# A change to a kernel

A Trainium2 kernel in Tile. Each change is traced through the code before it is run; then its result is given, and at the end why.

## The inputs

From the reference program:

~~~python
D_MODEL = 2048
BATCH = 1
SEQ = 256
DEPTH = 2
HEAD_DIM = 128
ATTN_WIDTH = D_MODEL // 2
N_Q_HEADS = ATTN_WIDTH // HEAD_DIM
N_KV_HEADS = max(1, N_Q_HEADS // 4)
GQA_GROUP = N_Q_HEADS // N_KV_HEADS
KV_WIDTH = N_KV_HEADS * HEAD_DIM
WINDOW = 128
BLOCK = 128
GMLP_WIDTH = D_MODEL - ATTN_WIDTH
GMLP_HEAD_DIM = 128
N_GMLP_HEADS = GMLP_WIDTH // GMLP_HEAD_DIM
CHUNK = 128
IN_WIDTH = ATTN_WIDTH + 2 * KV_WIDTH + 2 * GMLP_WIDTH
D_FF = 5632
CONV_WIDTH = 3
ROPE_THETA = 10000.0
EPS = 1e-6
MASK_VALUE = -1e30
kernel_name = "hybrid_window_gqa_sgu_convffn_encoder"
_drawn_inputs = setup_inputs
def setup_inputs(seed: int = 0) -> dict:
    key = jax.random.key(seed)
    ks = jax.random.split(key, 20)
    f32 = jnp.float32
    nrm = lambda k, shape, scale: jax.random.normal(k, shape, f32) * scale
    res_scale = (2.0 * DEPTH) ** -0.5
    return {
        "x": jax.random.normal(ks[0], (BATCH, SEQ, D_MODEL), f32),
        "norm1_g": 1.0 + nrm(ks[1], (DEPTH, D_MODEL), 0.02),
        "w_in": nrm(ks[2], (DEPTH, D_MODEL, IN_WIDTH), D_MODEL ** -0.5),
        "q_norm_g": 1.0 + nrm(ks[3], (DEPTH, HEAD_DIM), 0.02),
        "k_norm_g": 1.0 + nrm(ks[4], (DEPTH, HEAD_DIM), 0.02),
        "sink": nrm(ks[5], (DEPTH, N_Q_HEADS), 0.5),
        "sgu_ln_g": 1.0 + nrm(ks[6], (DEPTH, GMLP_WIDTH), 0.02),
        "sgu_ln_b": nrm(ks[7], (DEPTH, GMLP_WIDTH), 0.02),
        "w_s": nrm(ks[8], (DEPTH, N_GMLP_HEADS, CHUNK, CHUNK), 0.5 * CHUNK ** -0.5),
        "b_s": 1.0 + nrm(ks[9], (DEPTH, N_GMLP_HEADS, CHUNK), 0.02),
        "attn_out_g": 1.0 + nrm(ks[10], (DEPTH, ATTN_WIDTH), 0.02),
        "sgu_out_g": 1.0 + nrm(ks[11], (DEPTH, GMLP_WIDTH), 0.02),
        "w_o": nrm(ks[12], (DEPTH, D_MODEL, D_MODEL), D_MODEL ** -0.5 * res_scale),
        "norm2_g": 1.0 + nrm(ks[13], (DEPTH, D_MODEL), 0.02),
        "w_up": nrm(ks[14], (DEPTH, D_MODEL, 2 * D_FF), D_MODEL ** -0.5),
        "conv_w": nrm(ks[15], (DEPTH, CONV_WIDTH, 2 * D_FF), CONV_WIDTH ** -0.5),
        "conv_b": nrm(ks[16], (DEPTH, 2 * D_FF), 0.01),
        "w_down": nrm(ks[17], (DEPTH, D_FF, D_MODEL), D_FF ** -0.5 * res_scale),
    }
def setup_inputs(seed=0):
    import zlib
    import numpy as np
    out = dict(_drawn_inputs(seed))
    spreads = {}
    factors = {'norm1_g': 3.239,
     'q_norm_g': 8.0,
     'k_norm_g': 8.0,
     'sink': 8.0,
     'sgu_ln_g': 8.0,
     'sgu_ln_b': 8.0,
     'b_s': 7.399,
     'attn_out_g': 6.052,
     'sgu_out_g': 6.297,
     'norm2_g': 5.563,
     'conv_b': 8.0}
    for name, (base, spread) in spreads.items():
        noise = np.random.default_rng([zlib.crc32(name.encode()), seed]).standard_normal(out[name].shape)
        drawn = base * np.exp(spread * noise) if base else spread * noise
        out[name] = __import__('jax').numpy.asarray(drawn.astype(out[name].dtype))
    for name, factor in factors.items():
        out[name] = (out[name] * factor).astype(out[name].dtype)
    return out
~~~

## The kernel

This version passes the check below. Parts that the changes do not touch are left out, as marked.

~~~python
from contextlib import ExitStack
import concourse.bass as bass
import concourse.tile as tile
from concourse import mybir
from concourse.masks import make_identity
from concourse._compat import with_exitstack
F32 = mybir.dt.float32
F32R = mybir.dt.float32r
U16 = mybir.dt.uint16
AF = mybir.ActivationFunctionType
ALU = mybir.AluOpType
AX = mybir.AxisListType
P = 128
D = 2048
SEQ = 256
DEPTH = 2
DFF = 5632
HD = 128
NQ = 8
EPS = 1e-6
MASKED = -1e30
LOWEST = -3e38
NK = D // P
NF = DFF // P
W = 512
KB = 4
UW = 256
UB = 8
AHEAD = 100000
WARM = 10
C_N1, C_AG, C_SG, C_N2, C_CW = 0, 16, 24, 32, 48
N_COL = 48 + 4 * 2 * NF
R_QG, R_KG, R_SINK, R_LG, R_LB, R_BS = 0, 128, 256, 264, 264 + 1024, 264 + 2048
@with_exitstack
def encoder(ctx: ExitStack, tc: tile.TileContext, xT, x, w_in, w_gu, w_o, w_up, w_down, wsT, pcol, prow, rope, out):
    nc = tc.nc
    pool = lambda name, bufs, **kw: ctx.enter_context(tc.tile_pool(name=name, bufs=bufs, **kw))
    const = pool("const", 1)
    lay = pool("lay", 2)
    slots = pool("slots", 43)
    rowp = pool("rowp", 4)
    evp = pool("evp", 4)
    rawp = pool("rawp", 3)
    hip = pool("hip", 4)
    lop = pool("lop", 4)
    scr = pool("scr", 4)
    small = pool("small", 2)
    mmp = pool("mmp", 3, space=bass.MemoryType.PSUM)
    tpp = pool("tpp", 2, space=bass.MemoryType.PSUM)
    def sl(shape, dt=F32):
        return slots.tile(shape, dt, tag="sl", name="sl")
    def row(tag):
        return rowp.tile([P, W], F32, tag=tag, name=tag)
    def ev():
        return evp.tile([P, 2, SEQ], F32, tag="ev", name="ev")
    def sc(shape):
        return scr.tile(shape, F32, tag="sc", name="sc")
    def st(shape, tag):
        return small.tile(shape, F32, tag=tag, name=tag)
    def mm():
        return mmp.tile([P, 2, W], F32, tag="mm", name="mm")
    def tp(shape):
        return tpp.tile(shape, F32, tag="tp", name="tp")
    xr = const.tile([P, 2, D], F32, tag="xr", name="xr")
    def urgent():
        return tc.high_priority(offset=AHEAD)
    def load_first(dst, src):
        tc.keep_in_program_order(nc.sync.dma_start(dst, src))
    with urgent():
        pc = lay.tile([P, N_COL], F32, tag="pc", name="pc")
        nc.scalar.dma_start(pc[:, :C_CW], pcol[0, :, :C_CW])
    ones = const.tile([P, P], F32, tag="ones", name="ones")
    with urgent():
        nc.vector.memset(ones, 1.0)
        warm = tp([P, P])
        for _ in range(WARM):
            nc.tensor.matmul(warm, ones, ones, start=True, stop=True)
        xs = [sl([P, 2, SEQ]) for _ in range(2)]
        first_raws = [rawp.tile([P, 4 * W], F32, tag="raw", name="raw") for _ in range(2)]
        for k in range(KB):
            load_first(xs[k // 2][:, k % 2, :], xT[:, k, :])
            load_first(first_raws[0][:, k * W : (k + 1) * W], w_in[0, 2, :, k * W : (k + 1) * W])
        for k in range(KB):
            load_first(first_raws[1][:, k * W : (k + 1) * W], w_in[0, 0, :, k * W : (k + 1) * W])
    mhalf = const.tile([P, 8], F32, tag="mhalf", name="mhalf")
    nc.scalar.activation(mhalf, ones[:, :8], AF.Copy, scale=-0.5)
    def lo_part(lo, part, hi):
        nc.vector.tensor_tensor(out=lo, in0=part, in1=hi.bitcast(F32), op=ALU.subtract)
    def split_weights(src, loaded=None, later=None, step=2 * W):
        n = src.shape[-1]
        with urgent():
            raw = loaded
            if raw is None:
                raw = rawp.tile([P, 4 * W], F32, tag="raw", name="raw")
                nc.sync.dma_start(raw[:, :n], src)
            his, los = [], []
            for h in range(0, n, 2 * W):
                hi = hip.tile([P, 2 * W], F32R, tag="hi", name="hi")
                lo = lop.tile([P, 2 * W], F32R, tag="lo", name="lo") if later is None else None
                for a in range(0, 2 * W, step):
                    part = raw[:, h + a : h + a + step]
                    cs = slice(a, a + step)
                    nc.scalar.activation(hi[:, cs], part, AF.Copy)
                    if later is None:
                        lo_part(lo[:, cs], part, hi[:, cs])
                    else:
                        later.append((part, hi[:, cs]))
                his.append(hi)
                los.append(lo)
        return his, los
    def split_later(later):
        los = []
        with urgent():
            for part, hi in later:
                lo = lop.tile([P, 2 * W], F32R, tag="lo", name="lo")
                lo_part(lo, part, hi)
                los.append(lo)
        return los
    def latest(engine=mybir.EngineType.PE):
        return next(i for i in reversed(nc.cur_bb.bb.instructions) if i.engine == engine)
    waiting = []
    def let_in():
        for step in waiting[:]:
            waiting.remove(step)
            with tc.issue_after(latest()), urgent():
                step()
    def rows_by_cols(ps, acts, src, first, last, raw=None, apart=False):
        his, los = split_weights(src, raw, None, 2 * W if raw is None else W)
        def product(m, kk, part):
            cs = slice(kk % 2 * W, (kk % 2 + 1) * W)
            w = (his if part < 2 else los)[kk // 2][:, cs]
            nc.tensor.matmul(
                ps[m], acts[kk][:, part % 2, m * P : (m + 1) * P], w,
                start=first and kk == 0 and part == 0, stop=last and kk == KB - 1 and part == 2,
            )
        if apart:
            for m in range(2):
                for kk in range(KB):
                    for part in range(3):
                        product(m, kk, part)
            return
        for kk in range(KB):
            for m in range(2):
                product(m, kk, 0)
                product(m, kk, 1)
            for m in range(2):
                product(m, kk, 2)
            if kk == 1:
                let_in()
    def take(steps):
        for step in steps:
            with tc.issue_after(latest()):
                step()
    def unit(acts, w, steps=()):
        ps = mm()
        his, los = [], []
        for b in range(0, NK, UB):
            h, lo = split_weights(w[:, b * UW : (b + UB) * UW])
            his += h
            los += lo
        def tile_of(tiles, k, i):
            c = k % KB * UW + i * P
            return tiles[k // KB][:, c : c + P]
        for k in range(NK):
            for i in range(2):
                x1 = acts[k].rearrange("p a b -> p (a b)")
                nc.tensor.matmul(ps[:, i, :], tile_of(his, k, i), x1, start=k == 0, stop=False)
            if k == 5:
                let_in()
        for i in range(2):
            for k in range(NK):
                nc.tensor.matmul(
                    ps[:, i, :SEQ], tile_of(los, k, i), acts[k][:, 0, :], start=False, stop=k == NK - 1
                )
                if i == 0 and k == 1:
                    take(steps)
        return ps
    def pair(acts, ws):
        pss, his, los, later = [mm(), mm()], [], [], []
        for n, w in enumerate(ws):
            hs = []
            for b in range(0, len(acts), UB):
                h, lo = split_weights(w[:, b * UW : (b + UB) * UW], later=later if n else None)
                hs += h
                los += lo if n == 0 else []
            for k in range(len(acts)):
                for i in range(2):
                    c = k % KB * UW + i * P
                    x1 = acts[k].rearrange("p a b -> p (a b)")
                    nc.tensor.matmul(pss[n][:, i, :], hs[k // KB][:, c : c + P], x1, start=k == 0, stop=False)
        for n in range(2):
            los = split_later(later) if n else los
            for k in range(len(acts)):
                for i in range(2):
                    c = k % KB * UW + i * P
                    nc.tensor.matmul(
                        pss[n][:, i, :SEQ], los[k // KB][:, c : c + P], acts[k][:, 0, :], start=False, stop=k == len(acts) - 1
                    )
        return pss
    def opening(acts, ws, last_step):
        pss = [mm(), mm()]
        for b0, b1 in ((0, 2), (2, 3), (3, 4)):
            w0, w1 = b0 * KB * UW, b1 * KB * UW
            if b1 - b0 == 2:
                tiles = [split_weights(w[:, w0:w1]) for w in ws]
            else:
                with urgent():
                    raw = rawp.tile([P, 4 * W], F32, tag="raw", name="raw")
                    for n, w in enumerate(ws):
                        nc.sync.dma_start(raw[:, n * 2 * W : (n + 1) * 2 * W], w[:, w0:w1])
                his, los = split_weights(raw, raw)
                tiles = [([his[n]], [los[n]]) for n in range(2)]
            for n in range(2):
                for part in range(2):
                    if b1 == 4 and n == 0 and part:
                        last_step()
                    if part or b1 == 3:
                        let_in()
                    for k in range(b0 * KB, b1 * KB):
                        w = tiles[n][part][k // KB - b0]
                        for i in range(2):
                            wb = w[:, k % KB * UW + i * P : k % KB * UW + (i + 1) * P]
                            if part:
                                nc.tensor.matmul(
                                    pss[n][:, i, :SEQ], wb, acts[k][:, 0, :], start=False, stop=k == NK - 1
                                )
                            else:
                                x1 = acts[k].rearrange("p a b -> p (a b)")
                                nc.tensor.matmul(pss[n][:, i, :], wb, x1, start=k == 0, stop=False)
        return pss
    def joined(ps):
        with urgent():
            rest = ev()
            nc.scalar.copy(rest, ps[:, :, SEQ:])
            s = ev()
            nc.vector.tensor_tensor(out=s, in0=ps[:, :, :SEQ], in1=rest, op=ALU.add)
        return s
    def split_act(src, g):
        t = sl([P, 2, SEQ], F32R)
        nc.scalar.activation(t[:, 0, :], src, AF.Copy, scale=g)
        nc.vector.scalar_tensor_tensor(
            out=t[:, 1, :], in0=src, scalar=g, in1=t[:, 0, :].bitcast(F32), op0=ALU.mult, op1=ALU.subtract
        )
        return t
    def split_plain(src):
        t = sl([P, 2, SEQ], F32R)
        nc.scalar.activation(t[:, 0, :], src, AF.Copy)
        nc.vector.tensor_tensor(out=t[:, 1, :], in0=src, in1=t[:, 0, :].bitcast(F32), op=ALU.subtract)
        return t
    def parts(src, shape):
        hi, lo = sl(shape, F32R), sl(shape, F32R)
        nc.scalar.activation(hi, src, AF.Copy)
        nc.vector.tensor_tensor(out=lo, in0=src, in1=hi.bitcast(F32), op=ALU.subtract)
        return hi, lo
    def matmul3(out, a, b, start=True, stop=True):
        nc.tensor.matmul(out, a[0], b[0], start=start, stop=False)
        nc.tensor.matmul(out, a[0], b[1], start=False, stop=False)
        nc.tensor.matmul(out, a[1], b[0], start=False, stop=stop)
    def add_squares(acc, src, first):
        if first:
            nc.scalar.activation(acc, src, AF.Square)
        else:
            junk = sc([P, 2, SEQ])
            nc.scalar.activation(junk, src, AF.Square)
            nc.vector.tensor_tensor(out=acc, in0=acc, in1=junk, op=ALU.add)
    def inv_rms(sums, n, tag, width, r=None):
        v = st([P, width], tag + "v")
        nc.vector.tensor_scalar(v, sums, 1.0 / n, EPS, op0=ALU.mult, op1=ALU.add)
        r = st([P, width], tag + "r") if r is None else r
        nc.gpsimd.tensor_tensor(out=r, in0=v, in1=mhalf[:, :width], op=ALU.pow)
        return r
    def inv_rms_cols(acc, n, tag):
        nc.vector.tensor_tensor(out=acc[:, 0, :], in0=acc[:, 0, :], in1=acc[:, 1, :], op=ALU.add)
        got = st([P, 2], tag + "r")
        def turned():
            t = tp([P, 2, P])
            for m in range(2):
                nc.tensor.transpose(t[:, m, :], acc[:, 0, m * P : (m + 1) * P], ident)
            v = st([P, 2], tag + "s")
            nc.vector.tensor_reduce(out=v, in_=t, axis=AX.X, op=ALU.add)
            inv_rms(v, n, tag, 2, got)
        waiting.append(turned)
        return got
    def sum_squares(ssq, c, by_vector=False):
        for m in range(2):
            junk = sc([P, W])
            rows = xr[:, m, c * W : (c + 1) * W]
            if by_vector:
                nc.vector.tensor_tensor_reduce(
                    out=junk, in0=rows, in1=rows, scale=1.0, scalar=0.0,
                    op0=ALU.mult, op1=ALU.add, accum_out=ssq[:, m, c : c + 1],
                )
            else:
                nc.scalar.activation(junk, rows, AF.Square, accum_out=ssq[:, m, c : c + 1])
    def inv_rms_rows(ssq, tag):
        v = st([P, 2], tag + "s")
        nc.vector.tensor_reduce(out=v, in_=ssq, axis=AX.X, op=ALU.add)
        return inv_rms(v, D, tag, 2)
    def as_rows(r):
        rb = lay.tile([P, SEQ], F32, tag="rb", name="rb")
        def turned():
            t = tp([P, SEQ])
            for m in range(2):
                nc.tensor.transpose(t[:, m * P : (m + 1) * P], r[:, m : m + 1].to_broadcast([P, P]), ident)
            nc.scalar.copy(rb, t)
        waiting.append(turned)
        return rb
    def layer_params(l, eng):
        pc = lay.tile([P, N_COL], F32, tag="pc", name="pc")
        eng.dma_start(pc[:, :C_CW], pcol[l, :, :C_CW])
        return pc
    def layer_params_rest(l, pc, eng):
        qk = lay.tile([P, 264], F32, tag="qk", name="qk")
        eng.dma_start(qk, prow[l : l + 1, 0:264].partition_broadcast(P))
        eng.dma_start(pc[:, C_CW:], pcol[l, :, C_CW:])
        return qk
    def rope_tables(qk, ropes):
# ... lines 318 to 330 left out
        nsink = lay.tile([P, NQ], F32, tag="nsink", name="nsink")
        nc.vector.tensor_scalar_mul(nsink, qk[:, R_SINK : R_SINK + NQ], -1.0)
        return tabs, nsink
    def gating_tables(l):
        ws = [sl([P, 4, P]) for _ in range(2)]
        for i in range(2):
            nc.sync.dma_start(ws[i], wsT[l, :, 4 * i : 4 * i + 4, :])
        rows = []
        for r0 in (R_LG, R_LB, R_BS):
            for i in range(2):
                t = sl([P, W])
                nc.sync.dma_start(t, prow[l : l + 1, r0 + i * W : r0 + (i + 1) * W].partition_broadcast(P))
                rows.append(t)
        return ws, rows
    def apart(srcs):
        halves = []
        for src in srcs:
            h = sl([P, 2, 2 * P], U16)
            nc.scalar.copy(h, src.bitcast(U16).rearrange("p (n b) -> p b n", b=2))
            halves.append(h)
        return halves
    def sent(halves):
        tall = sl([P, 4, SEQ], U16)
        for m in range(2):
            nc.sync.dma_start_transpose(tall[:, :, m * P : (m + 1) * P], halves[m].rearrange("p b n -> p (b n)"))
        return tall
    def together(tall):
        t = sl([P, 2, SEQ])
        words = t.rearrange("p a b -> p (a b)").bitcast(U16).rearrange("p (n b) -> p b n", b=2)
        nc.scalar.copy(words, tall.rearrange("p (b a) n -> p b (a n)", b=2))
        return t
    def rotate(rows, m, nh, tab):
# ... lines 363 to 368 left out
        for lo, hi in ((0, 64), (64, 0)):
            nc.vector.tensor_tensor(
                out=b[:, :, lo : lo + 64],
                in0=v[:, :, hi : hi + 64],
                in1=tab[:, 1, m, lo : lo + 64].unsqueeze(1).to_broadcast([P, nh, 64]),
                op=ALU.mult,
            )
        nc.vector.tensor_tensor(out=a, in0=a, in1=b, op=ALU.add)
        return a
    def head_squares(rows, nh, ms):
        sq = sc([P, nh * HD])
        nc.scalar.activation(sq, rows, AF.Square)
        nc.vector.tensor_reduce(out=ms, in_=sq.rearrange("p (h d) -> p h d", d=HD), axis=AX.X, op=ALU.add)
    def gained(tiles, g0, pc):
        return [split_act(t[:, i, :], pc[:, g0 + 2 * j + i : g0 + 2 * j + i + 1]) for j, t in enumerate(tiles) for i in range(2)]
    def attend(g, ps, r, kT, v, tab, qk, nsink, acc, pc, outs):
        ms = st([P, 2, 4], "qms")
        rot = []
        for m in range(2):
            q = row("q")
            with urgent():
                nc.scalar.activation(q, ps[:, m, :], AF.Copy, scale=r[:, m : m + 1])
            head_squares(q, 4, ms[:, m, :])
            rot.append(rotate(q, m, 4, tab))
        qr = inv_rms(ms.rearrange("p a b -> p (a b)"), HD, "q", 8)
        qs = st([P, 8], "qs")
        nc.vector.tensor_scalar_mul(qs, qr, HD**-0.5)
        rows = [rot[m].rearrange("p h d -> p (h d)") for m in range(2)]
        halves = [apart([rows[m][:, h : h + 2 * HD] for m in range(2)]) for h in (0, 2 * HD)]
        yield
        talls = [sent(h) for h in halves]
# ... lines 400 to 467 left out
    ident = const.tile([P, P], F32, tag="ident", name="ident")
    make_identity(nc, ident)
    mask = const.tile([P, 2, SEQ], F32, tag="mask", name="mask")
# ... lines 471 to 480 left out
    hT = []
    def next_rows(c, gain, pcs, far=False):
        halves = [sl([P, 2, 2, SEQ], U16) for _ in range(2)]
        with urgent():
            for m in range(2):
                words = xr[:, m, c * W : (c + 1) * W].bitcast(U16)
                nc.scalar.copy(halves[m], words.rearrange("p (j n b) -> p j b n", j=2, b=2))
        tall = [sl([P, 4, SEQ], U16) for _ in range(2)]
        def asked():
            for j in range(2):
                for m in range(2):
                    half = halves[m][:, j, :, :].rearrange("p b n -> p (b n)")
                    nc.sync.dma_start_transpose(tall[j][:, :, m * P : (m + 1) * P], half)
            waiting.append(joined_halves if far else lambda: waiting.append(joined_halves))
        def joined_halves():
            for j in range(2):
                t = sl([P, 2, SEQ])
                words = t.rearrange("p a b -> p (a b)").bitcast(U16).rearrange("p (n b) -> p b n", b=2)
                nc.scalar.copy(words, tall[j].rearrange("p (b a) n -> p b (a n)", b=2))
                for i in range(2):
                    g = gain + 2 * (2 * c + j) + i
                    hT.append(split_act(t[:, i, :], pcs[:, g : g + 1]))
        waiting.append(asked)
    def first_rows(b):
        with urgent():
            for j in (2 * b, 2 * b + 1):
                if b:
                    t = sl([P, 2, SEQ])
                    nc.sync.dma_start(t, xT[:, 2 * j : 2 * j + 2, :])
                else:
                    t = xs[j]
                for i in range(2):
                    c = C_N1 + 2 * j + i
                    hT.append(split_act(t[:, i, :], pc[:, c : c + 1]))
    def residual(ps, c, r=None):
        with urgent():
            for m in range(2):
                to = xr[:, m, c * W : (c + 1) * W]
                if r is None:
                    nc.vector.tensor_tensor(out=to, in0=ps[m], in1=to, op=ALU.add)
                else:
                    nc.vector.scalar_tensor_tensor(
                        out=to, in0=ps[m], scalar=r[:, m : m + 1], in1=to, op0=ALU.mult, op1=ALU.add
                    )
    ssq = st([P, 2, 4], "ssq")
    NB = NK // KB
    for l in range(DEPTH):
        pc, qk = params
        acts = hT
        def in_rows(ps, c, b):
            src = w_in[l, c, :, b * KB * W : (b + 1) * KB * W]
            raw = first_raws.pop(0) if l == 0 and first_raws else None
            rows_by_cols(ps, acts[b * KB : b * KB + KB], src, b == 0, b == NB - 1, raw)
        psk, psq = mm(), mm()
        for b in range(NB):
            if l == 0:
                first_rows(b)
                with tc.issue_after(latest(mybir.EngineType.Activation)):
                    if b == 1:
                        ropes = const.tile([P, 2, 2, HD], F32, tag="ropes", name="ropes")
# ... lines 541 to 581 left out
        def sent_keys():
            ktall.append(sent(khalves))
        def turned_keys():
            kT.extend(parts(together(ktall[0]), [P, 2, SEQ]))
        def chunk(c, steps):
            t = mm()
            ps = [t[:, m, :] for m in range(2)]
            for b in range(NB):
                in_rows(ps, c, b)
                take(steps[b])
            return t
        def group_steps(g, ps):
            it = attend(g, ps, r1, kT, vs, tabs[0], qk, nsink, acca, pc, atts)
            return lambda: next(it)
        first = group_steps(0, psq)
        first()
        ps = chunk(1, [[sent_keys], [turned_keys, first], [], [first]] if l else [[], [], [sent_keys, first], [turned_keys]])
        r1b = as_rows(r1)
        second = group_steps(1, ps)
        second()
        ws, lrows = gating_tables(l)
        vn = []
        stats = st([P, 2, 2, 6], "bns")
        for i in range(2):
            if l:
                between = [[[first], [first], [], [first]], [[first, second], [first], [second, first], [second]]]
            else:
                between = [[[first], [first], [first], [second]], [[second], [], [first], [first]]]
            ps = chunk(3 + i, between[i])
            for m in range(2):
                t = row("vn")
                with urgent():
                    nc.scalar.activation(t, ps[:, m, :], AF.Copy, scale=r1[:, m : m + 1])
                nc.scalar.activation(t, t, AF.Gelu_apprx_tanh)
                nc.vector.bn_stats(out=stats[:, m, i, :], in_=t)
                vn.append(t)
        mv = st([P, 2, 2], "mv")
        for m in range(2):
# ... lines 620 to 623 left out
        nc.gpsimd.tensor_tensor(out=rstd, in0=var, in1=mhalf[:, :2], op=ALU.pow)
        r1b2 = r1b.unsqueeze(1).to_broadcast([P, 2, SEQ])
        sg, fs = [], []
        def gated(u, mid, end):
            s = joined(unit(acts, w_gu[l, u], mid))
            take(end)
            with urgent():
                nc.vector.tensor_tensor(out=s, in0=s, in1=r1b2, op=ALU.mult)
                t = sl([P, 2, SEQ])
                nc.scalar.activation(t, s, AF.Gelu_apprx_tanh)
            sg.append(t)
# ... lines 635 to 652 left out
        def normal(i):
            for m in range(2):
                t = vn[2 * i + m]
                nc.vector.tensor_scalar(t, t, mv[:, m, 0:1], rstd[:, m : m + 1], op0=ALU.subtract, op1=ALU.mult)
                nc.vector.tensor_tensor(out=t, in0=t, in1=lrows[i], op=ALU.mult)
                nc.vector.tensor_tensor(out=t, in0=t, in1=lrows[2 + i], op=ALU.add)
        accs = sl([P, 2, SEQ])
        def gate(u):
            with urgent():
                nc.vector.tensor_tensor(out=sg[u], in0=sg[u], in1=fs[u], op=ALU.mult)
                add_squares(accs, sg[u], u == 0)
# ... lines 664 to 670 left out
        else:
# ... lines 672 to 676 left out
            gated(3, [second, lambda: spatial(1)], [second, lambda: spatial(2)])
        waiting.append(lambda: spatial(3))
        gates = []
        hT = []
        ssq = st([P, 2, 4], "ssq")
        def out_rows(half, c, r):
            t = mm()
            ps = [t[:, m, :] for m in range(2)]
            for b in range(2):
                src = w_o[l, c, :, (half * 2 + b) * KB * W : (half * 2 + b + 1) * KB * W]
                rows_by_cols(ps, (atts, gates)[half][b * KB : b * KB + KB], src, b == 0, b == 1)
            residual(ps, c, r)
# ... lines 689 to 704 left out
        more = l + 1 < DEPTH
# ... lines 706 to 708 left out
        def convolved(ps, ch):
# ... lines 710 to 712 left out
            for i in range(2):
                col = lambda j: pc[:, C_CW + j * 2 * NF + ch + i : C_CW + j * 2 * NF + ch + i + 1]
                nc.scalar.activation(t[:, i, :], s[:, i, :], AF.Identity, bias=col(3), scale=col(1))
                nc.vector.scalar_tensor_tensor(
                    out=t[:, i, 1:], in0=s[:, i, : SEQ - 1], scalar=col(0), in1=t[:, i, 1:], op0=ALU.mult, op1=ALU.add
                )
                nc.vector.scalar_tensor_tensor(
                    out=t[:, i, : SEQ - 1], in0=s[:, i, 1:], scalar=col(2), in1=t[:, i, : SEQ - 1], op0=ALU.mult, op1=ALU.add
                )
            return t
        for f0, f1 in ((0, 24), (24, NF)):
            ys = []
            for f in range(f0, f1, 2):
                y = sl([P, 2, SEQ])
                if f == 0:
                    factor = lambda: r2b2.append(as_rows(inv_rms_rows(ssq, "y")).unsqueeze(1).to_broadcast([P, 2, SEQ]))
                    ps, ps2 = opening(acts2, [w_up[l, 0], w_up[l, NF // 2]], factor)
                else:
                    ps, ps2 = pair(acts2, [w_up[l, f // 2], w_up[l, (NF + f) // 2]])
                nc.scalar.activation(y, convolved(ps, f), AF.Silu)
                t = convolved(ps2, NF + f)
                nc.vector.tensor_tensor(out=y, in0=y, in1=t, op=ALU.mult)
                for i in range(2):
                    ys.append(split_plain(y[:, i, :]))
            last = f1 == NF
            if last and more:
                hT = []
                ssq = st([P, 2, 4], "ssq")
            for c in range(4):
                end = last and not more and c == 3
                ps = [tp([P, W]) for _ in range(2)] if end else (lambda t: [t[:, m, :] for m in range(2)])(mm())
                for k in range(f0, f1, KB):
                    src = w_down[l, c, :, k * W : (k + KB) * W]
                    rows_by_cols(ps, ys[k - f0 : k - f0 + KB], src, k == f0, k + KB == f1, None, end and k + KB == f1)
                if not (last and not more):
                    residual(ps, c)
                    if last:
                        next_rows(c, C_N1, params[0], c < 3)
                        sum_squares(ssq, c)
                    continue
                for m in range(2):
                    step = W // 2 if end and m else W
                    for a in range(0, W, step):
                        to = xr[:, m, c * W + a : c * W + a + step]
                        with urgent():
                            nc.vector.tensor_tensor(out=to, in0=ps[m][:, a : a + step], in1=to, op=ALU.add)
                        (nc.scalar if end and a else nc.sync).dma_start(out[:, m, c * W + a : c * W + a + step], to)
def kernel(x, norm1_g, w_in, q_norm_g, k_norm_g, sink, sgu_ln_g, sgu_ln_b, w_s, b_s,
           attn_out_g, sgu_out_g, w_o, norm2_g, w_up, conv_w, conv_b, w_down):
    import numpy as np
    import concourse.bacc as bacc
    from concourse.bass_utils import run_bass_kernel_spmd
    a = lambda v: np.asarray(v)
    L = DEPTH
    def blocks(w, n):
        w = w.reshape(L, -1, P, w.shape[2] // n, n).transpose(0, 3, 2, 1, 4)
        return np.ascontiguousarray(w.reshape(L, w.shape[1], P, -1))
    def cols(v):
        return a(v).reshape(L, -1, P).transpose(0, 2, 1)
    wi = a(w_in)
    NG = 3 * W
    xf = a(x).reshape(SEQ, D)
    arrays = {
        "xT": np.ascontiguousarray(xf.T.reshape(NK, P, SEQ).transpose(1, 0, 2)),
        "x": np.ascontiguousarray(xf.reshape(2, P, D).transpose(1, 0, 2)),
        "w_in": blocks(np.concatenate([wi[:, :, :NG], wi[:, :, NG + D // 2 :]], axis=2), W),
        "w_gu": blocks(wi[:, :, NG : NG + D // 2], UW),
        "w_o": blocks(a(w_o), W),
        "w_up": blocks(a(w_up), UW),
        "w_down": blocks(a(w_down), W),
        "wsT": np.ascontiguousarray(a(w_s).transpose(0, 3, 1, 2)),
        "pcol": np.ascontiguousarray(
            np.concatenate(
                [cols(norm1_g), cols(attn_out_g), cols(sgu_out_g), cols(norm2_g), cols(conv_w), cols(conv_b)], axis=2
            )
        ),
        "prow": np.ascontiguousarray(
            np.concatenate(
                [a(q_norm_g), a(k_norm_g), a(sink), a(sgu_ln_g), a(sgu_ln_b), a(b_s).reshape(L, -1)], axis=1
            )
        ),
    }
    freq = (10000.0 ** (-np.arange(0, HD, 2, dtype=np.float64) / HD)).astype(np.float32)
    ang = (np.arange(SEQ, dtype=np.float32)[:, None] * freq[None, :]).astype(np.float64)
    cos, sin = np.cos(ang).astype(np.float32), np.sin(ang).astype(np.float32)
    rope = np.stack([np.concatenate([cos, cos], 1), np.concatenate([-sin, sin], 1)])
    arrays["rope"] = np.ascontiguousarray(rope.reshape(2, 2, P, HD).transpose(2, 0, 1, 3))
    nc = bacc.Bacc("TRN2", target_bir_lowering=False, num_devices=1)
    args = [
        nc.dram_tensor(f"in_{n}", v.shape, mybir.dt.from_np(v.dtype), kind="ExternalInput").ap() for n, v in arrays.items()
    ]
    out = nc.dram_tensor("out_x", (P, 2, D), F32, kind="ExternalOutput").ap()
    with tile.TileContext(nc) as tc:
        encoder(tc, *args, out)
    r = run_bass_kernel_spmd(nc, [{f"in_{n}": v for n, v in arrays.items()}], core_ids=[0])
    return np.ascontiguousarray(np.asarray(r.results[0]["out_x"]).transpose(1, 0, 2)).reshape(x.shape)
~~~

## The check

Each version is built for the chip and then run in the instruction-level simulator with its race detector on. The run must end, and the outputs must be finite and agree with the reference within bounds. A version can fail by a data race, a semaphore race, a deadlock, NaN or inf, wrong values, a read of memory that it has not written, or a refusal by the build. The simulator fills memory that was never written with NaN and refuses most reads of bytes that still belong to an earlier tile. Tile gives a tile its slot at its first write; tiles of one tag take their slots in the order in which the code first writes them, while other ready work may be reordered; a deadlock over slots is found when the kernel is built. The race detector takes semaphore waits and drains, with what follows from them, as order. Queue order serves between TensorE's matmuls and transposes, except in the row-tile case below; on another engine it does not order a compute instruction's write after an earlier compute instruction's read, whatever the distance. It also counts as data races, when nothing orders them, two engines on one PSUM bank and 32-partition quadrant, reads included; two matmuls from different row tiles of one tiling mode into one bank and quadrant; and two Pool instructions in which different Q7 cores both read or both write the same 16 partitions, the cores being counted from each operand's start partition. A wait on an engine's compute instruction covers its earlier compute instructions. Most reads of SBUF or PSUM bytes last written under another tensor's name are refused, padding included.

## Change 1, to the kernel above

~~~diff
--- before.py
+++ after.py
@@ -28,6 +28,23 @@
 UB = 8
 AHEAD = 100000
 WARM = 10
+HALVES = ((0, 22), (22, NF))
+FAST = (4, 10, 16)
+def down_blocks(fast, pair, f0, f1):
+    c = (2 * pair, 2 * pair + 1)
+    if not fast:
+        return [((n,), tuple(range(k, min(k + KB, f1))), False) for n in c for k in range(f0, f1, KB)]
+    plain = [k for k in range(f0, f1) if k - f0 - (k - f0) % 2 not in FAST]
+    out = []
+    for i in range(0, len(plain), KB):
+        ks = tuple(plain[i : i + KB])
+        out.append(((c[0],), ks, False))
+        if i // KB < len(FAST):
+            out.append((c, (f0 + FAST[i // KB], f0 + FAST[i // KB] + 1), True))
+        out.append(((c[1],), ks, False))
+    return out
+def is_fast(half, pair):
+    return half == 0 or pair == 0
 C_N1, C_AG, C_SG, C_N2, C_CW = 0, 16, 24, 32, 48
 N_COL = 48 + 4 * 2 * NF
 R_QG, R_KG, R_SINK, R_LG, R_LB, R_BS = 0, 128, 256, 264, 264 + 1024, 264 + 2048
@@ -37,20 +54,20 @@
     pool = lambda name, bufs, **kw: ctx.enter_context(tc.tile_pool(name=name, bufs=bufs, **kw))
     const = pool("const", 1)
     lay = pool("lay", 2)
-    slots = pool("slots", 43)
-    rowp = pool("rowp", 4)
+    slots = pool("slots", 48)
     evp = pool("evp", 4)
     rawp = pool("rawp", 3)
-    hip = pool("hip", 4)
-    lop = pool("lop", 4)
+    hip = pool("hip", 3)
+    lop = pool("lop", 3)
+    sump = pool("sump", 1)
     scr = pool("scr", 4)
     small = pool("small", 2)
     mmp = pool("mmp", 3, space=bass.MemoryType.PSUM)
     tpp = pool("tpp", 2, space=bass.MemoryType.PSUM)
     def sl(shape, dt=F32):
         return slots.tile(shape, dt, tag="sl", name="sl")
-    def row(tag):
-        return rowp.tile([P, W], F32, tag=tag, name=tag)
+    def row():
+        return sl([P, W])
     def ev():
         return evp.tile([P, 2, SEQ], F32, tag="ev", name="ev")
     def sc(shape):
@@ -86,34 +103,35 @@
     nc.scalar.activation(mhalf, ones[:, :8], AF.Copy, scale=-0.5)
     def lo_part(lo, part, hi):
         nc.vector.tensor_tensor(out=lo, in0=part, in1=hi.bitcast(F32), op=ALU.subtract)
-    def split_weights(src, loaded=None, later=None, step=2 * W):
+    def hi_tile():
+        return hip.tile([P, 4 * W], F32R, tag="hi", name="hi")
+    def lo_tile():
+        return lop.tile([P, 4 * W], F32R, tag="lo", name="lo")
+    def raw_tile():
+        return rawp.tile([P, 4 * W], F32, tag="raw", name="raw")
+    def split_weights(src, loaded=None, later=None, step=4 * W):
         n = src.shape[-1]
         with urgent():
             raw = loaded
             if raw is None:
-                raw = rawp.tile([P, 4 * W], F32, tag="raw", name="raw")
+                raw = raw_tile()
                 nc.sync.dma_start(raw[:, :n], src)
-            his, los = [], []
-            for h in range(0, n, 2 * W):
-                hi = hip.tile([P, 2 * W], F32R, tag="hi", name="hi")
-                lo = lop.tile([P, 2 * W], F32R, tag="lo", name="lo") if later is None else None
-                for a in range(0, 2 * W, step):
-                    part = raw[:, h + a : h + a + step]
-                    cs = slice(a, a + step)
-                    nc.scalar.activation(hi[:, cs], part, AF.Copy)
-                    if later is None:
-                        lo_part(lo[:, cs], part, hi[:, cs])
-                    else:
-                        later.append((part, hi[:, cs]))
-                his.append(hi)
-                los.append(lo)
-        return his, los
+            hi = hi_tile()
+            lo = lo_tile() if later is None else None
+            for a in range(0, n, step):
+                cs = slice(a, a + step)
+                nc.scalar.activation(hi[:, cs], raw[:, cs], AF.Copy)
+                if later is None:
+                    lo_part(lo[:, cs], raw[:, cs], hi[:, cs])
+            if later is not None:
+                later.append((raw[:, :n], hi[:, :n]))
+        return hi, lo
     def split_later(later):
         los = []
         with urgent():
             for part, hi in later:
-                lo = lop.tile([P, 2 * W], F32R, tag="lo", name="lo")
-                lo_part(lo, part, hi)
+                lo = lo_tile()
+                lo_part(lo[:, : part.shape[-1]], part, hi)
                 los.append(lo)
         return los
     def latest(engine=mybir.EngineType.PE):
@@ -125,10 +143,9 @@
             with tc.issue_after(latest()), urgent():
                 step()
     def rows_by_cols(ps, acts, src, first, last, raw=None, apart=False):
-        his, los = split_weights(src, raw, None, 2 * W if raw is None else W)
+        hi, lo = split_weights(src, raw, None, 4 * W if raw is None else W)
         def product(m, kk, part):
-            cs = slice(kk % 2 * W, (kk % 2 + 1) * W)
-            w = (his if part < 2 else los)[kk // 2][:, cs]
+            w = (hi if part < 2 else lo)[:, kk * W : (kk + 1) * W]
             nc.tensor.matmul(
                 ps[m], acts[kk][:, part % 2, m * P : (m + 1) * P], w,
                 start=first and kk == 0 and part == 0, stop=last and kk == KB - 1 and part == 2,
@@ -147,6 +164,89 @@
                 product(m, kk, 2)
             if kk == 1:
                 let_in()
+    def direct(ps, acts, src, fresh, done, apart=False):
+        hi, lo = split_weights(src)
+        def product(m, kk, part):
+            w = (hi if part < 2 else lo)[:, kk * W : (kk + 1) * W]
+            first = m not in fresh
+            fresh.add(m)
+            nc.tensor.matmul(
+                ps[m], acts[kk][:, part % 2, m * P : (m + 1) * P], w,
+                start=first, stop=done and kk == len(acts) - 1 and part == 2,
+            )
+        if apart:
+            for m in range(2):
+                for kk in range(len(acts)):
+                    for part in range(3):
+                        product(m, kk, part)
+            return
+        for kk in range(len(acts)):
+            for m in range(2):
+                product(m, kk, 0)
+                product(m, kk, 1)
+            for m in range(2):
+                product(m, kk, 2)
+            if kk == 1:
+                let_in()
+    def mixed(y):
+        t = y.rearrange("p a (m t) -> p (a m) t", t=P)
+        e = sl([P, 4, P])
+        a21 = t[:, 1:2, :].to_broadcast([P, 2, P])
+        nc.vector.tensor_tensor(out=e[:, 0:2, :], in0=a21, in1=t[:, 0:4:3, :], op=ALU.subtract)
+        nc.vector.tensor_tensor(out=e[:, 2, :], in0=t[:, 0, :], in1=e[:, 1, :], op=ALU.subtract)
+        nc.vector.tensor_tensor(out=e[:, 3, :], in0=t[:, 2, :], in1=e[:, 2, :], op=ALU.subtract)
+        return parts(e.rearrange("p a t -> p (a t)"), [P, W])
+    def seven(left, right, more, acts, mix, src, used_left, used_right, first, last):
+        with urgent():
+            raw = raw_tile()
+            nc.sync.dma_start(raw, src)
+            hi, lo, his, los = hi_tile(), lo_tile(), hi_tile(), lo_tile()
+            sums = sump.tile([P, 4 * W], F32, tag="sums", name="sums")
+            nc.scalar.activation(hi[:, : 3 * W], raw[:, : 3 * W], AF.Copy)
+            b = raw.rearrange("p (g c) -> p g c", c=W)
+            s = sums.rearrange("p (g c) -> p g c", c=W)
+            b12 = b[:, 3:4, :].to_broadcast([P, 2, W])
+            nc.vector.tensor_tensor(out=s[:, 0:2, :], in0=b12, in1=b[:, 0:3:2, :], op=ALU.add)
+            nc.vector.tensor_tensor(out=s[:, 2, :], in0=s[:, 0, :], in1=b[:, 2, :], op=ALU.add)
+            nc.vector.tensor_tensor(out=s[:, 3, :], in0=s[:, 2, :], in1=b[:, 1, :], op=ALU.add)
+            nc.scalar.activation(his, sums, AF.Copy)
+            lo_part(lo[:, : 3 * W], raw[:, : 3 * W], hi[:, : 3 * W])
+            lo_part(los, sums, his)
+        def own(kk, m):
+            return [acts[kk][:, j, m * P : (m + 1) * P] for j in range(2)]
+        def mix_of(j):
+            return [t[:, j * P : (j + 1) * P] for t in mix]
+        used_more = set() if first else set(range(4))
+        for ps, used, m, a, w, g in (
+            (left, used_left, 0, own(1, 0), (hi, lo), 1),
+            (right, used_right, 0, mix_of(3), (hi, lo), 2),
+            (more, used_more, 0, own(0, 0), (hi, lo), 0),
+            (more, used_more, 1, mix_of(2), (his, los), 2),
+            (more, used_more, 2, mix_of(1), (his, los), 0),
+            (more, used_more, 3, mix_of(0), (his, los), 1),
+            (left, used_left, 1, own(1, 1), (his, los), 3),
+        ):
+            cs = slice(g * W, (g + 1) * W)
+            new = m not in used
+            used.add(m)
+            nc.tensor.matmul(ps[m], a[0], w[0][:, cs], start=new, stop=False)
+            nc.tensor.matmul(ps[m], a[1], w[0][:, cs], start=False, stop=False)
+            nc.tensor.matmul(ps[m], a[0], w[1][:, cs], start=False, stop=ps is more and last)
+    def seven_out(more, c):
+        t, v, r = ev(), ev(), ev()
+        t, v, r = [a.rearrange("p a b -> p (a b)") for a in (t, v, r)]
+        l, h = slice(c * W, (c + 1) * W), slice((c + 1) * W, (c + 2) * W)
+        with urgent():
+            nc.scalar.copy(t, more[0])
+            nc.vector.tensor_tensor(out=v, in0=t, in1=more[1], op=ALU.subtract)
+            nc.vector.tensor_tensor(out=r, in0=more[2], in1=v, op=ALU.subtract)
+            nc.vector.tensor_tensor(out=xr[:, 1, l], in0=xr[:, 1, l], in1=more[3], op=ALU.subtract)
+            nc.vector.tensor_tensor(out=xr[:, 1, h], in0=xr[:, 1, h], in1=more[3], op=ALU.add)
+        nc.vector.tensor_tensor(out=xr[:, 0, l], in0=xr[:, 0, l], in1=t, op=ALU.add)
+        nc.vector.tensor_tensor(out=xr[:, 1, l], in0=xr[:, 1, l], in1=v, op=ALU.add)
+        nc.vector.tensor_tensor(
+            out=xr[:, :, h], in0=xr[:, :, h], in1=r.unsqueeze(1).to_broadcast([P, 2, W]), op=ALU.add
+        )
     def take(steps):
         for step in steps:
             with tc.issue_after(latest()):
@@ -156,11 +256,11 @@
         his, los = [], []
         for b in range(0, NK, UB):
             h, lo = split_weights(w[:, b * UW : (b + UB) * UW])
-            his += h
-            los += lo
+            his.append(h)
+            los.append(lo)
         def tile_of(tiles, k, i):
-            c = k % KB * UW + i * P
-            return tiles[k // KB][:, c : c + P]
+            c = k % UB * UW + i * P
+            return tiles[k // UB][:, c : c + P]
         for k in range(NK):
             for i in range(2):
                 x1 = acts[k].rearrange("p a b -> p (a b)")
@@ -181,20 +281,21 @@
             hs = []
             for b in range(0, len(acts), UB):
                 h, lo = split_weights(w[:, b * UW : (b + UB) * UW], later=later if n else None)
-                hs += h
-                los += lo if n == 0 else []
+                hs.append(h)
+                if n == 0:
+                    los.append(lo)
             for k in range(len(acts)):
                 for i in range(2):
-                    c = k % KB * UW + i * P
+                    c = k % UB * UW + i * P
                     x1 = acts[k].rearrange("p a b -> p (a b)")
-                    nc.tensor.matmul(pss[n][:, i, :], hs[k // KB][:, c : c + P], x1, start=k == 0, stop=False)
+                    nc.tensor.matmul(pss[n][:, i, :], hs[k // UB][:, c : c + P], x1, start=k == 0, stop=False)
         for n in range(2):
             los = split_later(later) if n else los
             for k in range(len(acts)):
                 for i in range(2):
-                    c = k % KB * UW + i * P
+                    c = k % UB * UW + i * P
                     nc.tensor.matmul(
-                        pss[n][:, i, :SEQ], los[k // KB][:, c : c + P], acts[k][:, 0, :], start=False, stop=k == len(acts) - 1
+                        pss[n][:, i, :SEQ], los[k // UB][:, c : c + P], acts[k][:, 0, :], start=False, stop=k == len(acts) - 1
                     )
         return pss
     def opening(acts, ws, last_step):
@@ -205,11 +306,11 @@
                 tiles = [split_weights(w[:, w0:w1]) for w in ws]
             else:
                 with urgent():
-                    raw = rawp.tile([P, 4 * W], F32, tag="raw", name="raw")
+                    raw = raw_tile()
                     for n, w in enumerate(ws):
                         nc.sync.dma_start(raw[:, n * 2 * W : (n + 1) * 2 * W], w[:, w0:w1])
-                his, los = split_weights(raw, raw)
-                tiles = [([his[n]], [los[n]]) for n in range(2)]
+                both = split_weights(raw, raw)
+                tiles = [[t[:, n * 2 * W : (n + 1) * 2 * W] for t in both] for n in range(2)]
             for n in range(2):
                 for part in range(2):
                     if b1 == 4 and n == 0 and part:
@@ -217,9 +318,9 @@
                     if part or b1 == 3:
                         let_in()
                     for k in range(b0 * KB, b1 * KB):
-                        w = tiles[n][part][k // KB - b0]
+                        w = tiles[n][part]
                         for i in range(2):
-                            wb = w[:, k % KB * UW + i * P : k % KB * UW + (i + 1) * P]
+                            wb = w[:, (k - b0 * KB) * UW + i * P : (k - b0 * KB) * UW + (i + 1) * P]
                             if part:
                                 nc.tensor.matmul(
                                     pss[n][:, i, :SEQ], wb, acts[k][:, 0, :], start=False, stop=k == NK - 1
@@ -385,7 +486,7 @@
         ms = st([P, 2, 4], "qms")
         rot = []
         for m in range(2):
-            q = row("q")
+            q = row()
             with urgent():
                 nc.scalar.activation(q, ps[:, m, :], AF.Copy, scale=r[:, m : m + 1])
             head_squares(q, 4, ms[:, m, :])
@@ -609,7 +710,7 @@
                 between = [[[first], [first], [first], [second]], [[second], [], [first], [first]]]
             ps = chunk(3 + i, between[i])
             for m in range(2):
-                t = row("vn")
+                t = row()
                 with urgent():
                     nc.scalar.activation(t, ps[:, m, :], AF.Copy, scale=r1[:, m : m + 1])
                 nc.scalar.activation(t, t, AF.Gelu_apprx_tanh)
@@ -720,8 +821,9 @@
                     out=t[:, i, : SEQ - 1], in0=s[:, i, 1:], scalar=col(2), in1=t[:, i, : SEQ - 1], op0=ALU.mult, op1=ALU.add
                 )
             return t
-        for f0, f1 in ((0, 24), (24, NF)):
-            ys = []
+        w_at = 0
+        for half, (f0, f1) in enumerate(HALVES):
+            ys, mixes = [], {}
             for f in range(f0, f1, 2):
                 y = sl([P, 2, SEQ])
                 if f == 0:
@@ -734,22 +836,19 @@
                 nc.vector.tensor_tensor(out=y, in0=y, in1=t, op=ALU.mult)
                 for i in range(2):
                     ys.append(split_plain(y[:, i, :]))
+                if f - f0 in FAST:
+                    mixes[f - f0] = mixed(y)
             last = f1 == NF
             if last and more:
                 hT = []
                 ssq = st([P, 2, 4], "ssq")
-            for c in range(4):
-                end = last and not more and c == 3
-                ps = [tp([P, W]) for _ in range(2)] if end else (lambda t: [t[:, m, :] for m in range(2)])(mm())
-                for k in range(f0, f1, KB):
-                    src = w_down[l, c, :, k * W : (k + KB) * W]
-                    rows_by_cols(ps, ys[k - f0 : k - f0 + KB], src, k == f0, k + KB == f1, None, end and k + KB == f1)
+            def done(c, ps, end):
                 if not (last and not more):
                     residual(ps, c)
                     if last:
                         next_rows(c, C_N1, params[0], c < 3)
                         sum_squares(ssq, c)
-                    continue
+                    return
                 for m in range(2):
                     step = W // 2 if end and m else W
                     for a in range(0, W, step):
@@ -757,6 +856,38 @@
                         with urgent():
                             nc.vector.tensor_tensor(out=to, in0=ps[m][:, a : a + step], in1=to, op=ALU.add)
                         (nc.scalar if end and a else nc.sync).dma_start(out[:, m, c * W + a : c * W + a + step], to)
+            for group in range(2):
+                fast = is_fast(half, group)
+                blocks = down_blocks(fast, group, f0, f1)
+                sums, fresh = {}, {}
+                n_fast = 0
+                for n, (cs, ks, sevenfold) in enumerate(blocks):
+                    end = last and not more and cs[0] == 3
+                    for c in cs:
+                        if c not in sums:
+                            t = None if end else mm()
+                            sums[c] = [tp([P, W]) for _ in range(2)] if end else [t[:, m, :] for m in range(2)]
+                            fresh[c] = set()
+                    src = w_down[l, :, w_at : w_at + len(cs) * len(ks) * W]
+                    w_at += len(cs) * len(ks) * W
+                    acts = [ys[k - f0] for k in ks]
+                    if sevenfold:
+                        if n_fast == 0:
+                            t = mm()
+                            extra = [t[:, 0, :], t[:, 1, :], tp([P, W]), tp([P, W])]
+                        seven(
+                            sums[cs[0]], sums[cs[1]], extra, acts, mixes[ks[0] - f0], src,
+                            fresh[cs[0]], fresh[cs[1]], n_fast == 0, n_fast == len(FAST) - 1,
+                        )
+                        n_fast += 1
+                        if n_fast == len(FAST):
+                            seven_out(extra, cs[0])
+                        continue
+                    c = cs[0]
+                    finished = not any(c in b[0] for b in blocks[n + 1 :])
+                    direct(sums[c], acts, src, fresh[c], finished, end and finished)
+                    if finished:
+                        done(c, sums[c], end)
 def kernel(x, norm1_g, w_in, q_norm_g, k_norm_g, sink, sgu_ln_g, sgu_ln_b, w_s, b_s,
            attn_out_g, sgu_out_g, w_o, norm2_g, w_up, conv_w, conv_b, w_down):
     import numpy as np
@@ -767,6 +898,19 @@
     def blocks(w, n):
         w = w.reshape(L, -1, P, w.shape[2] // n, n).transpose(0, 3, 2, 1, 4)
         return np.ascontiguousarray(w.reshape(L, w.shape[1], P, -1))
+    def down(w):
+        w = w.reshape(L, NF, P, 4, W)
+        places = []
+        for half, (f0, f1) in enumerate(HALVES):
+            for pair in range(2):
+                for cs, ks, fast in down_blocks(is_fast(half, pair), pair, f0, f1):
+                    if fast:
+                        places += [(ks[0], cs[0]), (ks[1], cs[0]), (ks[1], cs[1]), (ks[0], cs[1])]
+                    else:
+                        places += [(k, cs[0]) for k in ks]
+        ks, cs = (np.array(v) for v in zip(*places))
+        w = w[:, ks, :, cs, :].transpose(1, 2, 0, 3)
+        return np.ascontiguousarray(w.reshape(L, P, -1))
     def cols(v):
         return a(v).reshape(L, -1, P).transpose(0, 2, 1)
     wi = a(w_in)
@@ -779,7 +923,7 @@
         "w_gu": blocks(wi[:, :, NG : NG + D // 2], UW),
         "w_o": blocks(a(w_o), W),
         "w_up": blocks(a(w_up), UW),
-        "w_down": blocks(a(w_down), W),
+        "w_down": down(a(w_down)),
         "wsT": np.ascontiguousarray(a(w_s).transpose(0, 3, 1, 2)),
         "pcol": np.ascontiguousarray(
             np.concatenate(
@@ -797,7 +941,7 @@
     cos, sin = np.cos(ang).astype(np.float32), np.sin(ang).astype(np.float32)
     rope = np.stack([np.concatenate([cos, cos], 1), np.concatenate([-sin, sin], 1)])
     arrays["rope"] = np.ascontiguousarray(rope.reshape(2, 2, P, HD).transpose(2, 0, 1, 3))
-    nc = bacc.Bacc("TRN2", target_bir_lowering=False, num_devices=1)
+    nc = bacc.Bacc("TRN2", target_bir_lowering=False, num_devices=1, dynamic_dma_scratch_size=1024)
     args = [
         nc.dram_tensor(f"in_{n}", v.shape, mybir.dt.from_np(v.dtype), kind="ExternalInput").ap() for n, v in arrays.items()
     ]
~~~

### Trace

1. Hunks in order.
- `HALVES`, `FAST`, `down_blocks`, `is_fast`: block lists for `w_down`.
- Pools: `slots` 43→48, `rowp` removed, `hip`/`lop` 3 bufs, new `sump`; `row()` moves to tag `sl`.
- `split_weights`, `split_later`: `hi`/`lo` tiles of [P, 2048].
- `rows_by_cols`, `unit`, `pair`, `opening`: re-indexed to the wide tiles.
- New `direct`, `mixed`, `seven`, `seven_out`: tags `sl`, `raw`, `hi`, `lo`, `sums`, `ev`, `mm`, `tp`, and `xr`.
- Down loop: groups of two column blocks, `w_at` offsets, `done`.
- Host: `down()` layout, `dynamic_dma_scratch_size=1024`.

2. Does SBUF fit? Bytes per partition:
- `slots` 48×2048 = 98304; `evp` 8192; `rawp` 24576; `hip` 24576; `lop` 24576; `sump` 8192; `scr` 8192 (largest printed shape 2048 B).
- `const`: `xr` 16384, `ones` 512, `mhalf` 32, `ident` 512, `mask` 2048, `ropes` 2048 = 21536.
- `lay`, 2 bufs: `pc` 400×4 = 1600, `qk` 1056, `rb` 1024, `nsink` 32, giving 7424.
- Sum: 225568.

The Trainium skill, "SBUF — State Buffer", gives 224 KiB = 229376 active, less the descriptor scratch; with 1024 that is 228352. That leaves about 2,600 for `small` (about 25 tags × 2 × 32–96 B, near 2000) and tables.

The `tabs` allocation in rope_tables is left out, so the total cannot be closed. The old version summed to about 207136 printed against about 212,800, so the unseen part was at most about 5,700. The printed lines show no overflow, but the margin is thin.

3. Do the wide tiles index correctly?
- `unit`: each call loads 8×256 = 2048 columns. k=9, i=1 gives `c = 1*256+128` in tile 1, matching global column 9×256+128.
- `opening`, (2,3): `w0:w1` = 2048:3072, 1024 columns each. k=11, i=1 gives 3×256+128 = 896, ending at 1024.
- `direct` with 2 chunks (non-fast, ks = 42, 43): n = 1024, step 2048, so `cs = slice(0, 2048)` and `nc.scalar.activation(hi[:, cs], raw[:, cs], AF.Copy)` reads 2048 columns. The load was `nc.sync.dma_start(raw[:, :n], src)`, only 1024.

4. Is that short block reached? `is_fast(1, 1)` is false, so `down_blocks` gives `range(k, min(k + KB, f1))` for k = 22, 26, …, 42. The last is (42, 43), since 22 chunks do not divide by 4. `src` has 1×2×512 = 1024 columns.

`direct` calls `split_weights(src)` with the default `step=4 * W`. Columns 1024:2048 of this `raw` tile are never written. The slot has held earlier `raw` tiles that wrote all 2048 columns, so those bytes still belong to an earlier tile. `lo_part(lo[:, cs], raw[:, cs], hi[:, cs])` reads them too.

The slice is not clipped to n, and `raw` is [P, 2048]. The earlier tile carries the same name "raw", but the simulator refuses most reads of bytes that still belong to an earlier tile. This occurs on every schedule in layer 0, half 1, c=2, if the build succeeds. In fast groups `plain` has 22−6 = 16 chunks, four full blocks, so they are unaffected.

5. Does the build deadlock over `hi`/`lo` first? In `pair`, weight 0 takes hi A, B and lo a, b. Weight 1 takes hi C, D with 3 slots. D needs A's release, and A's readers are its `lo_part` and the n=0 hi matmuls, all issued before the matmuls on D.

`raw`: r0 and r1 free after their lo parts, r2 and r3 stay until `split_later`, which fits 3 slots. `lo` c takes the third slot; d needs a, whose readers (n=0 lo matmuls, k<8) precede it. No cycle forms.

In `seven`, `hi`, `his` and `lo`, `los` need two slots each; the previous block's tiles free after earlier matmuls. `sums` frees after `lo_part(los, sums, his)`.

6. PSUM slots in a fast group. `sums[c0]`, `sums[c1]` and `extra`'s `t` take all 3 `mm` slots; both `tp` slots go to `extra`. That is 6+2 = 8 banks.

Block order is c0, fast, c1, c0, fast, c1, c0, fast, c1, c0, c1. `seven_out` follows the third fast block and releases `extra`. `let_in()` inside `direct` could run a step that needs `tp` while both are held.

Printed steps that take `tp` are `turned` in `as_rows` and `inv_rms_cols`. The `as_rows` step is let in within `opening`. During the down loop `waiting` holds `asked` and `joined_halves`, which use `sl` only. The `end` tiles come in half 1, group 1, after `extra` is gone.

7. Slots of `sl`. In half 0: `acts2` 16, `ys` 22, mixes 6 make 44, plus `y`, `e` and whatever convolved allocates (left out). Before: 16+24 = 40 of 43, a margin of 3; now a margin of 4.

At half 1's down loop: `ys` 22, mixes 6, `hT` growing. After group 0 the mixes free. At c=3 the `ys` are finished and `hT` reaches 16. At c=2: 22 + 8 `hT` + halves 2 + tall 2 + t 2 + 4 stays below 48.

`row()` adds 4 `vn` and the `q` tiles to the attention phase against 5 more slots. The attend lines are left out, so that count stays open.

8. PSUM accumulation. Each of `left[m]`, `right[m]`, `more[j]` is 512 fp32, a full bank, with one `start`. `right[0]` starts in `seven`; `right[1]` starts in the next `direct`, since `fresh` holds only 0. Every `seven_out` instruction has at most one PSUM input, legal on VectorE.

9. The algebra, with t = (a11, a21, a12, a22) and b0 = B11, b1 = B21, b2 = B22, b3 = B12.
- e0 = a21−a11, e1 = a21−a22, e2 = a11−a21+a22, e3 = a12−e2.
- s0 = B12+B11, s1 = B12+B22, s2 = B11+B12+B22, s3 = s2+B21.
- C11 = a12·B21 + a11·B11, as required.
- C21 = a22·s3 − e0·s1 + a11·B11 − e2·s2. B11: a22+a11−e2 = a21. B21: a22. B12 and B22: a22−a21+a11−e2 = 0.
- r = e1·s0 − a11·B11 + e2·s2. C12 = e3·B22 + r. B11: e1−a11+e2 = 0. B12: e1+e2 = a11. B22: a12.
- C22 = r + e0·s1. B12: a11+e0 = a21. B22: e2+e0 = a22.

All four agree. The host `places` order matches b0..b3, and `w[:, ks, :, cs, :]` has shape (176, L, P, W), transposed to (L, P, 176, W).

10. Weighing. The arithmetic and indexing hold. Two build-time risks come earlier but are not shown by printed lines: SBUF space with about 2,600 bytes spare, and `sl` slots in attention. The certain fault is step 4: the ScalarE copy in `split_weights` reads `raw[:, 1024:2048]` for the block (42, 43), bytes this tile never wrote. The forecast is a refused read of an earlier tile's data.

Verdict before the run: it reads memory that it has not written, or goes out of bounds (chance of passing: 7 in 100).

### Result

The version read memory that it had not written, or went out of bounds.

~~~text
RuntimeError: Attempt to read data for sbuf tensor raw_7908 (id: 1075) accessed memory that's potentially conflicting with
  - raw_7818 (line 111, id: 1066)
~~~

## Trying a fix

Steps 3 and 4 found this fault. The reader is `raw_7908`, a half-loaded tile for a (42, 43) block; the earlier owner is `raw_7818`, made at line 111. The slice must end at `n`, which also bounds `lo_part`. Every other printed `split_weights` call covers 2048 columns.

~~~diff
--- before.py
+++ after.py
@@ -120,5 +120,5 @@
             lo = lo_tile() if later is None else None
             for a in range(0, n, step):
-                cs = slice(a, a + step)
+                cs = slice(a, min(a + step, n))
                 nc.scalar.activation(hi[:, cs], raw[:, cs], AF.Copy)
                 if later is None:
~~~

For a two-chunk block the copy and `lo_part` now cover columns 0 to 1024, exactly what the DMA wrote and what `direct` reads with `kk` 0 and 1. Full blocks keep their slices, and no tile, slot or space total changes, so a build that already succeeded should succeed again. The remaining risk is a later fault hidden by this one, in the second layer or in the final outputs; the algebra and layout recount cleanly, so passing is likely. Chance of passing: 91 in 100.

The patched version passed the check.

The run confirms that the clipped slice cures the refused read: the patched version passed, though it was not run on a chip. The extra columns are no longer copied or subtracted, and the other tiles and block lists stay as change 1 made them, so nothing of the change is given up and no order is added. No other printed call needs mending.

## Why change 1 failed

The rule comes from the check and the message: the simulator refuses most reads of bytes that still belong to an earlier tile. The original halves held 24 and 20 chunks, both multiples of 4, so each `raw` tile was loaded in full, and its loop `range(0, n, 2 * W)` stopped at n.

By the code a chip's output would not change (not run): `direct` multiplies only `[:, kk * W : (kk + 1) * W]` for kk = 0, 1, so columns 1024:2048 of `hi` and `lo` are never used in that block.

The trace in hindsight. Steps 3 and 4 decided it, and both hold.

Step 2 rested on a guessed `small` size and the left-out rope_tables lines; step 7 rested on the left-out attend and convolved lines. The runs settle both: the build succeeded, so SBUF fits and the `sl`, `hi`, `lo` and `tp` slots do not deadlock. The pass of the patched version bears out step 9's algebra within the check's bounds.

To carry over. When a change alters block boundaries or widens a helper's step, run the last block by hand. Compare the columns the DMA loads (`:n`) with the columns the following instructions slice from the full-width tile.
